# A change to a kernel

A Trainium2 kernel in raw Bass. Each change is traced through the code before it is run; then its result is given, and at the end why.

## The inputs

From the reference program:

~~~python
D_MODEL = 1024
BATCH = 1
SEQ = 512
DEPTH = 1
GRID_W = 64
CTX_LEN = 256
D_HYENA = 512
HYENA_ORDER = 2
FILTER_EMB = 33
FILTER_WIDTH = 64
FILTER_TARGET = 1e-2
FAST_DECAY_PCT = 0.3
SLOW_DECAY_PCT = 1.5
N_HEADS = 4
HEAD_DIM = 64
D_ATTN = N_HEADS * 2 * HEAD_DIM
ROPE_BASE = 10000.0
Q_BLOCK = 128
D_FF = ((8 * D_MODEL + 3 * 256 - 1) // (3 * 256)) * 256
EPS = 1e-6
OFF_Q = (HYENA_ORDER + 1) * D_HYENA
OFF_K = OFF_Q + D_ATTN
OFF_V = OFF_K + D_ATTN
OFF_G = OFF_V + D_ATTN
N_COLS = OFF_G + 2 * D_MODEL
DEPTH_2 = 2
N_MIXERS = 2
CHUNK = 128
GMLP_WIDTH = 2 * D_MODEL
GMLP_GROUPS = 8
GMLP_GROUP_DIM = GMLP_WIDTH // GMLP_GROUPS
FOX_HEAD_DIM = 64
FOX_HEADS = D_MODEL // FOX_HEAD_DIM
FOX_WIDTH = FOX_HEADS * FOX_HEAD_DIM
D_FF_2 = 4 * D_MODEL
N_GMLP = (DEPTH_2 + 1) // 2
N_FOX = DEPTH_2 // 2
RMS_EPS = 1e-6
LN_EPS = 1e-5
_drawn_inputs = setup_inputs
def setup_inputs(seed=0):
    out = dict(first_inputs(seed))
    for name, value in second_inputs(seed + 1).items():
        if name != "x":
            out[name + "_2"] = value
    return out
def setup_inputs(seed=0):
    import zlib
    import numpy as np
    out = dict(_drawn_inputs(seed))
    spreads = {}
    factors = {'g_mix_post': 2.955,
     'g_ffn_post': 3.081,
     'hy_conv_b': 8.0,
     'hy_f_b1': 3.416,
     'hy_f_b2': 2.826,
     'hy_f_freq': 8.0,
     'lambda_q1': 8.0,
     'lambda_k1': 8.0,
     'lambda_q2': 3.493,
     'att_subln_g': 4.174,
     'gmlp_ln_g_2': 7.426,
     'gmlp_ln_b_2': 7.322,
     'fox_q_g_2': 8.0,
     'fox_k_g_2': 8.0,
     'mix_norm_g_2': 3.221}
    for name, (base, spread) in spreads.items():
        noise = np.random.default_rng([zlib.crc32(name.encode()), seed]).standard_normal(out[name].shape)
        drawn = base * np.exp(spread * noise) if base else spread * noise
        out[name] = __import__('jax').numpy.asarray(drawn.astype(out[name].dtype))
    for name, factor in factors.items():
        out[name] = (out[name] * factor).astype(out[name].dtype)
    return out
~~~

## The kernel

This version passes the check below. Parts that the changes do not touch are left out, as marked.

~~~python
import math
from contextlib import ExitStack
import concourse.bass as bass
from concourse import mybir
F32 = mybir.dt.float32
F32R = mybir.dt.float32r
ALU = mybir.AluOpType
ACT = mybir.ActivationFunctionType
AX = mybir.AxisListType
P = 128
D = 1024
KD = D // P
L = 512
NT = L // P
CTX = 256
NKEY = L + CTX
KT = NKEY // P
HEADS = 4
HY = 512
HC = HY // P
FF = 2816
FC = FF // P
EPS = 1e-6
LN_EPS = 1e-5
LAM_INIT = 0.2
MAGIC = 12582912.0
RING = 4
ADA_T = 48
CTX_T = 16
CTX_POOL = ADA_T // RING
def ada_chunk(u):
    return u // RING if u % RING == 0 else CTX_POOL + u // RING * 3 + u % RING - 1
PHASES = [("hyena", 12, 12), ("qkv", 12, 12), ("mix", 24, 32), ("wout", 8, 8), ("gateup", 44, 44),
# ... lines 34 to 37 left out
TB, CB = {}, {}
# ... lines 39 to 43 left out
TILES = _t
COLS, NCOLS = {}, 0
# ... lines 46 to 51 left out
AFTER_POST = ["ffn_pre", "g_mix"]
NORMS = ["mix_pre", "ctx", "mix_post", "ffn_pre", "ffn_post", "g_mix", "mlp0", "fox", "mlp1"]
def build(nc, a):
    ctx = ExitStack()
    with ctx:
        def sb(name, shape, dt=F32):
            return ctx.enter_context(nc.sbuf_tensor(name, shape, dt))
        def sem(name):
            return ctx.enter_context(nc.semaphore(name))
        def overlay(start, specs):
            with ExitStack() as s:
                if start:
                    s.enter_context(nc.sbuf_tensor(f"gap_{specs[0][0]}", [P, start // 4], F32))
                return [s.enter_context(nc.sbuf_tensor(n, sh, dt)) for n, sh, dt in specs]
        KB = 1024
# ... lines 67 to 77 left out
        ident = sb("ident", [P, P])
# ... lines 79 to 86 left out
        tmp = [work[:, 2 + i, :] for i in range(2)]
# ... lines 88 to 91 left out
        HB = 0
        BIG = 32 * KB
# ... lines 94 to 98 left out
        Gr, Gs = [Gr0, Gr1], [Gs0, Gs1]
# ... lines 100 to 102 left out
            ("hd", [65, L], F32), ("targ", [64, L], F32), ("tn", [64, L], F32), ("fab", [P, 2, 2, HY], F32)])
        (hb,) = overlay(BIG + 8 * KB, [("hbias", [1, 2, HY], F32)])
        (prod,) = overlay(BIG + 83 * KB, [("ada_prod", [P, 2, D], F32)])
        (xsq,) = overlay(BIG, [("x_squares", [P, 2, L], F32)])
        Cm, Sm, n0, n1, x2T, uT, pad0, pad1 = overlay(BIG + 32 * KB, [
            ("c_half", [P, NT, HY], F32), ("s_half", [P, NT, HY], F32), ("n0", [P, NT, HY], F32),
            ("n1", [P, NT, HY], F32), ("x2T", [P, HC, L], F32), ("uT", [P, 8, L], F32),
            ("pad0", [P, L + 2], F32), ("pad1", [P, L + 2], F32)])
        pads = [pad0, pad1]
        (pw,) = overlay(BIG + 72 * KB, [("pointwise", [P, 2, 4, L], F32)])
        zhi, zlo, ohi, olo = overlay(BIG, [("z_hi", [P, HC, L], F32R), ("z_lo", [P, HC, L], F32R),
                                           ("o_hi", [P, HC, L], F32R), ("o_lo", [P, HC, L], F32R)])
        hch, hcl, qT, kT, vN, cxT, cosT, sinT, qe, r1, r2 = overlay(BIG + 16 * KB, [
            ("hc_hi", [P, KD, CTX], F32R), ("hc_lo", [P, KD, CTX], F32R), ("qT", [P, HEADS, L], F32),
            ("kT", [P, HEADS, NKEY], F32), ("vN", [P, HEADS, KT, P], F32), ("ctxT", [P, KD, CTX], F32),
            ("cosT", [P, L], F32), ("sinT", [P, L], F32), ("qe", [P, 2, NKEY], F32),
            ("r1", [P, L], F32), ("r2", [P, L], F32)])
        pp, aT = overlay(BIG + 64 * KB, [("pp", [P, 2, 2, NKEY], F32), ("aT", [P, KT, L], F32)])
        mxh, mxl, sgm, mt = overlay(BIG + 32 * KB, [("mixed_hi", [P, KD, L], F32R), ("mixed_lo", [P, KD, L], F32R),
# ... lines 122 to 137 left out
        with ExitStack() as s:
            bank = [s.enter_context(nc.psum_tensor(f"bank{i}", [P, L], F32)) for i in range(8)]
        acc, aux = bank[0:4], bank[4:8]
        with ExitStack() as s:
            sc0, sc1, trT = (s.enter_context(nc.psum_tensor(n, [P, 2 * L], F32)) for n in ("scores0", "scores1", "weightsT"))
# ... lines 143 to 150 left out
            "consts", "c_silu", "ada_ready", "lam_prod", "lam_mm", "lam_exp", "lam_ready"))
        f_mm, f_arg, f_sin, f_ab, f_eo, g_mm, g_used, f_e0, f_dec = (sem(n) for n in (
            "f_mm", "f_arg", "f_sin", "f_ab", "f_eo", "g_mm", "g_used", "f_e0", "f_dec"))
        nm_sq, nm_sum, nm_std, nm_rstd, nm_tmp, h_hi, h_lo, x_new = (sem(n) for n in (
            "nm_sq", "nm_sum", "nm_std", "nm_rstd", "nm_tmp", "h_hi_s", "h_lo_s", "x_new"))
        nm_ssq, nm_dsq, nm_used, x_squared, x_summed = (sem(n) for n in ("nm_ssq", "nm_dsq", "nm_used", "x_squared", "x_summed"))
        hy_pad, hy_conv, hy_tr, hy_nat = (sem(n) for n in ("hy_pad", "hy_conv", "hy_tr", "hy_nat"))
        hy_u, hy_pw, hy_y, hy_inv, hy_yd, hy_z, hy_zhi, hy_zlo = (sem(n) for n in (
            "hy_u", "hy_pw", "hy_y", "hy_inv", "hy_yd", "hy_z", "hy_zhi", "hy_zlo"))
        v_step = sem("v_step")
        x_sg, x_g1, x_gl, x_ln, log_done = (sem(n) for n in ("x_sg", "x_g1", "x_gl", "x_ln", "log_done"))
        d_crow = [sem(f"d_crow{i}") for i in range(2)]
        kv_ev, q_rot, q_done, v_tr, v_nat = (sem(n) for n in (
            "kv_ev", "q_rot", "q_done", "v_tr", "v_nat"))
        a_s, a_mx, a_p, a_cm, a_tr, a_ev, a_o, a_sq, a_ss, a_std, a_tmp, a_hi, a_lo, a_ch = (sem(n) for n in (
            "a_s", "a_mx", "a_p", "a_cm", "a_tr", "a_ev", "a_o", "a_sq", "a_ss", "a_std", "a_tmp", "a_hi", "a_lo", "a_ch"))
        m_sg, m_t, m_sum, m_hi, m_lo = (sem(n) for n in ("m_sg", "m_t", "m_sum", "m_hi", "m_lo"))
        o_ev = sem("o_ev")
        s_silu, s_prod, s_hi, s_lo, f_ev = (sem(n) for n in ("s_silu", "s_prod", "s_hi", "s_lo", "f_ev"))
# ... lines 170 to 179 left out
        def col(name, k=0, n=1, rows=P):
            return cols[0:rows, COLS[name] + k:COLS[name] + k + n]
        ACOL = {"mix_pre": 0, "ctx": 8, "mix_post": 16, "ffn_pre": 24, "ffn_post": 32}
        def adac(part, k, which=0):
            m = (part * KD + k) * 2 + which
            return ada[:, m:m + 1]
# ... lines 186 to 198 left out
        def fox_steps(engine, step):
            step(0, None, None, 0)
            step(1, 0, None, 1)
            with engine.Fori(0, 3) as j:
                step(j * 2 + 2, j * 2 + 1, j * 2, 0)
                step(j * 2 + 3, j * 2 + 2, j * 2 + 1, 1)
            step(None, 7, 6, 0)
            step(None, None, 7, 1)
        ATT_STEPS = HEADS * NT
        def att_col(n, m):
            return 8 + 8 * (n % 2) + 4 * m
        SUMMED = [n for n in NORMS[1:] if n not in AFTER_POST]
        EVAC = SUMMED[1:]
        POST = ["mix_post", "ffn_post"]
        PRE = [n for n in NORMS if n not in ("mix_post", "ffn_post")]
        block = ctx.enter_context(nc.Block())
        @block.sync
        def _(sp):
# ... lines 217 to 225 left out
            for s in range(RING):
                sp.dma_start(raw[s][:], a["w"][s:s + 1].rearrange("o p k n -> p (o k) n")).then_inc(w_landed[s], 16)
            sp.dma_start(C0[:], a["dft"][0]).then_inc(d_dft0, 16)
            sp.dma_start(S0[:], a["dft"][1]).then_inc(d_dft0, 16)
            with sp.Fori(1, ADA_T // RING) as i:
                for s in range(RING):
# ... lines 232 to 256 left out
            def ctx_product(j):
                g.wait_ge(w_landed[0], 16 * j + 16)
                if j >= 2:
                    g.wait_ge(c_sum, j - 1)
                g.tensor_tensor(cprod[j % 2][:], raw[0][:].rearrange("p k n -> p (k n)"), cvec[:, 1, :], ALU.mult).then_inc(c_prod, 1)
# ... lines 262 to 289 left out
        def _(act):
            A = nc.scalar.activation
            act.wait_ge(d_filt, 48)
            act.dma_start(ident[:], a["ident"]).then_inc(d_x, 16)
            act.dma_start(rot[:], a["rot"]).then_inc(d_x, 16)
            act.dma_start(cmask[:], a["cmask"]).then_inc(d_x, 16)
            def one(ap):
                return ap.rearrange("p (o n) -> p o n", o=1)
            def hi_split(v, s, first=False):
                act.wait_ge(w_landed[s], v * 4 + (16 * (ADA_T // RING) + 16 - 4 * s))
                if not first:
                    act.wait_ge(w_used, v - (RING - 1))
                A(whi[s][:], raw[s][:], ACT.Copy).then_inc(w_hi, 1)
            roots = [0]
            def inverse_root(out, mean_square, done, eps=0, scale=1.0, W=L):
                A(std[:, 0:W], mean_square, ACT.Ln, bias=epsc[:, eps:eps + 1], scale=scale).then_inc(log_done, 1)
                roots[0] += 1
                act.wait_ge(log_done, roots[0])
                A(out, std[:, 0:W], ACT.Exp, scale=-0.5).then_inc(done, 1)
            def roots_table():
                act.preload_act_table_set("natural_log_exp_and_others")
            def norm_act(name):
                W = norm_of(name)[5]
# ... lines 313 to 326 left out
            def norm_apply_act(name):
                n = PRE.index(name)
                _, _, sh, hi_, _, W = norm_of(name)
                for k in range(KD):
                    act.wait_ge(nm_tmp, n * KD + k + 1)
                    A(hi_[:, k, :], tmp[k % 2][:, 0:W], ACT.Identity, bias=sh(k)).then_inc(h_hi, 1)
            act.wait_ge(d_cols, 16)
            for j in range(2):
# ... lines 335 to 348 left out
            def ctx_sum(j):
                act.wait_ge(c_prod, j + 1)
                A(cprod[j % 2][:], cprod[j % 2][:], ACT.Copy, accum_out=ada[:, 2 * j + 1:2 * j + 2]).then_inc(c_sum, 1)
            for q in range(8):
                o, f = q // 4, q % 4
# ... lines 354 to 359 left out
                A(Gr[o][:, f, :], aux[2 * (q % 2)][:], ACT.Copy, scale=1.0 / HY)
                A(Gs[o][:, f, :], aux[2 * (q % 2) + 1][:], ACT.Copy, scale=1.0 / HY).then_inc(g_used, 1)
            act.dma_start(Cm[:], a["dft"][2]).then_inc(d_dft, 16)
            act.dma_start(Sm[:], a["dft"][3]).then_inc(d_dft, 16)
            norm_apply_act("mix_pre")
            for u in range(12):
# ... lines 366 to 370 left out
                if u == 0:
                    act.wait_ge(hy_pad, 1)
                if u >= 2:
                    act.wait_ge(hy_conv, u - 1)
                A(pads[u % 2][:, 1:L + 1], acc[u % 4][:], ACT.Copy).then_inc(c_free, 1)
            for c in range(8):
                act.wait_ge(hy_tr, c + 1)
                dst = n0 if c < 4 else n1
                A(dst[:, :, (c % 4) * P:(c % 4 + 1) * P], aux[c % 2][:].rearrange("p (t n) -> p t n", t=NT), ACT.Copy).then_inc(hy_nat, 1)
            for c in range(HC):
                act.wait_ge(hy_z, c + 1)
                A(zhi[:, c, :], tmp[c % 2][:], ACT.Copy).then_inc(hy_zhi, 1)
            act.wait_ge(hy_zlo, HC)
            act.dma_start(cxT[:], a["ctxT"]).then_inc(d_att, 16)
            act.dma_start(cosT[:], a["rope"][0]).then_inc(d_att, 16)
            act.dma_start(sinT[:], a["rope"][1]).then_inc(d_att, 16)
            def v_natural(h):
                act.wait_ge(v_tr, h + 1)
                A(vN[:, h, 0:4, :], aux[2][:].rearrange("p (t n) -> p t n", t=4), ACT.Copy)
                A(vN[:, h, 4:6, :], aux[3][:, 0:CTX].rearrange("p (t n) -> p t n", t=2), ACT.Copy).then_inc(v_nat, 1)
            for u in range(12):
                t = TB["qkv"] + u
# ... lines 393 to 396 left out
                if u >= 10:
                    act.wait_ge(v_tr, u - 9)
                A(qe[:, u % 2, 0:L], acc[t % 4][:], ACT.Copy).then_inc(c_free, 1)
                if u == 2:
                    norm_act("ctx")
                if u == 3:
                    norm_apply_act("ctx")
                if u >= 4:
                    A(kT[:, u - 4, L:NKEY] if u < 8 else qe[:, u % 2, L:NKEY], aux[u % 2][:, 0:CTX], ACT.Copy).then_inc(kv_ev, 1)
                if u >= 9:
                    v_natural(u - 9)
            v_natural(3)
            for n in range(ATT_STEPS + 4):
# ... lines 410 to 417 left out
                if 2 <= n < ATT_STEPS + 2:
# ... lines 419 to 422 left out
                    A(aT[:, 0:4, qi * P:(qi + 1) * P], trT[:, 0:L].rearrange("p (t n) -> p t n", t=4), ACT.Copy)
                    A(aT[:, 4:6, qi * P:(qi + 1) * P], trT[:, L:NKEY].rearrange("p (t n) -> p t n", t=2), ACT.Copy).then_inc(a_ev, 1)
                if n > NT:
                    h = (n - 2) // NT - 1
# ... lines 427 to 432 left out
                    if n % NT == 0 and h >= 0:
                        act.wait_ge(a_tmp, h + 1)
                        A(ohi[:, h, :], tmp[0][:], ACT.Copy).then_inc(a_hi, 1)
            act.wait_ge(a_tmp, HEADS)
            A(ohi[:, HEADS - 1, :], tmp[0][:], ACT.Copy).then_inc(a_hi, 1)
            act.preload_act_table(ACT.Sigmoid)
            with act.Fori(0, 2) as i:
                for jj in range(4):
# ... lines 441 to 448 left out
                    act.wait_ge(m_sum, i * 4 + (jj + 1))
                    A(mxh[:, bass.ds(i * 4 + jj, 1), :], one(mt[:, jj % 2, 0, :]), ACT.Copy).then_inc(m_hi, 1)
            roots_table()
            for u in range(8):
# ... lines 453 to 484 left out
            def g_u(i):
                for s in range(RING):
                    v = i * RING + (TB["g_in"] + 16 + s)
                    hi_split(v + 2, (s + 2) % RING)
                    act.wait_ge(w_used, v + 1)
                    A(guT[:, bass.ds(i * 4 + s, 1), :], acc[s][:].rearrange("p (o n) -> p o n", o=1), ACT.Gelu_apprx_tanh).then_inc(c_free, 1)
# ... lines 491 to 513 left out
            def mlp_up(i, base, nbase):
                for s in range(RING):
                    v = i * RING + (base + s)
                    hi_split(v + 2, (s + 2) % RING)
                    act.wait_ge(w_used, v + 1)
                    A(sq[s % 2][:], acc[s][:], ACT.Relu).then_inc(c_free, 1)
                    act.wait_ge(m_rsq, i * RING + (nbase + s + 1))
                    A(mh[:, bass.ds(i * 4 + s, 1), :], tmp[s % 2][:].rearrange("p (o n) -> p o n", o=1), ACT.Copy).then_inc(m_rhi, 1)
            def mlp(layer, last):
                for half in range(2):
                    n = layer * 2 + half
                    with act.Fori(0, 4) as i:
                        mlp_up(i, TB[f"up{layer}{'ab'[half]}"], n * 16)
                    b = TB[f"dn{layer}{'ab'[half]}"]
                    for v in range(b, b + 16):
                        if v + 2 < TILES:
                            hi_split(v + 2, (v + 2) % RING)
# ... lines 531 to 551 left out
            def fox_act(g, a_, b_, par):
# ... lines 553 to 557 left out
                def weights_out(pair, n):
                    e, qi = n // 4, n % 4
                    act.wait_ge(x_pt, pair * 8 + (n + 1))
                    A(fpT[:, e, 0:qi + 1, qi * P:(qi + 1) * P], aux[2][:, 0:(qi + 1) * P].rearrange("p (t n) -> p t n", n=P), ACT.Copy).then_inc(x_pe, 1)
                for n in range(8):
# ... lines 563 to 575 left out
                    if a_ is not None:
                        e, qi = n // 4, n % 4
                        W = (qi + 1) * P
# ... lines 579 to 605 left out
            def one_of(index):
                return bass.ds(index, 1)
# ... lines 608 to 618 left out
        def _(pe):
            mm = nc.tensor.matmul
            def tile(v, s, bank_, xh, xl, blocks=8, start=True, stop=True, last=True, first_block=0, free=None, last_in=None):
                pe.wait_ge(w_lo, v + 1)
                if free is not None:
                    pe.wait_ge(c_free, free)
                for k in range(blocks):
                    b = first_block + k
                    if last_in is not None and k == blocks - 1:
                        pe.wait_ge(*last_in)
                    m1 = mm(bank_, whi[s][:, b, :], xh[k], start=start and k == 0, stop=False)
                    mm(bank_, whi[s][:, b, :], xl[k], start=False, stop=False)
                    m1 = mm(bank_, wlo[s][:, b, :], xh[k], start=False, stop=stop and k == blocks - 1)
                if last:
                    m1.then_inc(w_used, 1)
            def chunks(t, n0, n1):
                return [t[:, k, :] for k in range(n0, n1)]
            def norm_pe(name):
                W = norm_of(name)[5]
                if name in AFTER_POST:
                    m = AFTER_POST.index(name)
                    for k in range(KD):
                        pe.wait_ge(nm_sq, m * KD + k + 1)
                        mm(aux[3][:], ones_d[:], sq[k % 2][:], start=k == 0, stop=k == KD - 1).then_inc(nm_used, 1)
                elif name == "mix_pre":
                    for k in range(KD):
                        pe.wait_ge(x_squared, k + 1)
                        mm(acc[3][:], ones_d[:], xsq[:, k % 2, :], start=k == 0, stop=k == KD - 1).then_inc(x_summed, 1)
                else:
                    pe.wait_ge(nm_ssq, (SUMMED.index(name) + 1) * KD)
                    mm(aux[3][:, 0:W], ones_d[:], ssq[:, 0:W], start=True, stop=True).then_inc(nm_sum, 1)
            def first_tiles(v, norm):
                n = PRE.index(norm)
                pe.wait_ge(w_lo, v + 2)
                for k in range(KD):
                    pe.wait_ge(h_lo, n * KD + k + 1)
                    for s in range(2):
                        mm(acc[s][:], whi[s][:, k, :], hh[:, k, :], start=k == 0, stop=False)
                        mm(acc[s][:], whi[s][:, k, :], hl[:, k, :], start=False, stop=False)
                        m1 = mm(acc[s][:], wlo[s][:, k, :], hh[:, k, :], start=False, stop=k == KD - 1)
                        if k == KD - 1:
                            m1.then_inc(w_used, 1)
            def first_group(name, norm):
                pe.wait_ge(c_free, CB[name])
                first_tiles(TB[name], norm)
                for s in range(2, 4):
                    tile(TB[name] + s, s, acc[s][:], *H)
            H = (chunks(hh, 0, KD), chunks(hl, 0, KD))
# ... lines 667 to 696 left out
            pe.wait_ge(g_used, 8)
            first_group("hyena", "mix_pre")
            for u in range(4, 12):
                tile(u, u % 4, acc[u % 4][:], *H, free=CB["hyena"] + u - 3)
            pe.wait_ge(d_x, 64)
            for c in range(8):
                pe.wait_ge(hy_conv, c + 1)
                if c >= 2:
                    pe.wait_ge(hy_nat, c - 1)
                for t in range(NT):
                    m1 = nc.tensor.transpose(aux[c % 2][:, t * P:(t + 1) * P], uT[:, c, t * P:(t + 1) * P], ident[:])
                m1.then_inc(hy_tr, 1)
            pe.wait_ge(hy_nat, 8)
            pe.wait_ge(d_dft, 32)
            pe.wait_ge(c_free, CB["qkv"])
            for o in range(2):
                if o:
                    pe.wait_ge(hy_yd, NT)
                for f in range(4):
                    if o * 4 + f >= 2:
                        pe.wait_ge(hy_pw, o * 4 + f - 1)
                    for r, mat in enumerate((Cm, Sm)):
                        for t in range(NT):
                            m1 = mm(aux[2 * (f % 2) + r][:], mat[:, t, f * P:(f + 1) * P], n0[:, t, :],
                                    start=t == 0, stop=t == NT - 1)
                    m1.then_inc(hy_u, 1)
                pe.wait_ge(hy_y, o * 4 + 4)
                for t in range(NT):
                    for r, (mat, y) in enumerate(((Cm, Gr[o]), (Sm, Gs[o]))):
                        for f in range(4):
                            lhs, rhs = (mat, y) if o == 0 else (y, mat)
                            m1 = mm(acc[t][:], lhs[:, f, t * P:(t + 1) * P], rhs[:, f, :],
                                    start=(r == 0 and f == 0), stop=(r == 1 and f == 3))
                    m1.then_inc(hy_inv, 1)
            def rotate(u):
                pe.wait_ge(c_free, CB["qkv"] + u + 1)
                if u:
                    pe.wait_ge(q_done, u)
                mm(aux[2][:], rot[:], qe[:, u % 2, 0:L], start=True, stop=True).then_inc(q_rot, 1)
            def v_transposes(h):
                pe.wait_ge(c_free, CB["qkv"] + h + 9)
                pe.wait_ge(kv_ev, h + 5)
                if h == 0:
                    pe.wait_ge(q_done, 8)
                else:
                    pe.wait_ge(v_nat, h)
                for t in range(KT):
                    b = aux[2] if t < 4 else aux[3]
                    m1 = nc.tensor.transpose(b[:, (t % 4) * P:(t % 4 + 1) * P], qe[:, h % 2, t * P:(t + 1) * P], ident[:])
                m1.then_inc(v_tr, 1)
            for u in range(12):
                v = TB["qkv"] + u
                if u < 4:
                    pe.wait_ge(hy_z, u + 1)
                tile(v, v % 4, acc[v % 4][:], *H, free=CB["qkv"] + u - 3, last=u < 4)
                if u >= 4:
                    if u == 4:
                        pe.wait_ge(h_lo, 2 * KD)
                    if u >= 6:
                        pe.wait_ge(kv_ev, u - 5)
                    for k in range(KD):
                        b = aux[u % 2][:, 0:CTX]
                        mm(b, whi[v % 4][:, k, :], hch[:, k, :], start=k == 0, stop=False)
                        mm(b, whi[v % 4][:, k, :], hcl[:, k, :], start=False, stop=False)
                        m1 = mm(b, wlo[v % 4][:, k, :], hch[:, k, :], start=False, stop=k == KD - 1)
                    m1.then_inc(w_used, 1)
                if u == 2:
                    norm_pe("ctx")
                if 1 <= u < 9:
                    rotate(u - 1)
                if u >= 9:
                    v_transposes(u - 9)
            v_transposes(3)
            pe.wait_ge(c_free, CB["mix"])
            pe.wait_ge(kv_ev, 8)
            pe.wait_ge(q_done, 8)
# ... lines 773 to 837 left out
            def g_in(i):
                for s in range(4):
                    tile(i * 4 + (TB["g_in"] + s), s, acc[s][:], *H, free=i * 4 + (CB["g_in"] + s - 3))
# ... lines 841 to 854 left out
            def spatial(c):
                pe.wait_ge(gvn, c + 1)
                if c >= 4:
                    pe.wait_ge(gta, c - 3)
                for t in range(NT):
                    m1 = mm(acc[c % 4][:, t * P:(t + 1) * P], vn[:, c % 2, t * P:(t + 1) * P], wsT[:, c // 2, :], start=True, stop=True)
                m1.then_inc(gsp, 1)
# ... lines 862 to 873 left out
            def wide(name, xh, xl, lo_done, count):
                with pe.Fori(0, 2) as i:
                    for cc in range(4):
                        for part in range(2):
                            tile(i * 8 + (TB[name] + 2 * cc + part), (2 * cc + part) % 4, acc[cc][:], chunks(xh, 8 * part, 8 * part + 8),
                                 chunks(xl, 8 * part, 8 * part + 8), start=part == 0, stop=part == 1,
                                 free=i * 4 + (CB[name] + cc - 3) if part == 0 else None,
                                 last_in=(lo_done, count) if cc == 0 and part == 1 else None)
            wide("g_out", ghi, glo, glos, 16)
            def mlp(layer):
                for half in range(2):
                    up, dn = f"up{layer}{'ab'[half]}", f"dn{layer}{'ab'[half]}"
                    if half == 0:
                        first_group(up, f"mlp{layer}")
                    with pe.Fori(1 if half == 0 else 0, 4) as i:
                        for s in range(4):
                            tile(i * 4 + (TB[up] + s), s, acc[s][:], *H, free=i * 4 + (CB[up] + s - 3),
                                 last_in=(c_free, CB[up]) if s == 0 else None)
                    n = 16 * (layer * 2 + half + 1)
                    pe.wait_ge(m_rlo, n - 1)
                    wide(dn, mh, ml, m_rlo, n)
# ... lines 895 to 908 left out
                def half(n):
                    s, part = n // 2, n % 2
                    if part == 0 and a_ is not None:
                        freed, count = ((x_qk, g * 2 - 1), (x_qk, g * 2), (x_vt, g), (x_gt, g))[s]
                        pe.wait_ge(freed, count)
                    if n == 6:
                        pe.wait_ge(x_std, g * 2 + 2)
                    tile(g * RING + (TB["fox"] + s), s, acc[s][:], chunks(hh, 4 * part, 4 * part + 4), chunks(hl, 4 * part, 4 * part + 4),
                         blocks=4, first_block=4 * part, start=part == 0, stop=part == 1, last=part == 1)
                def score(n):
                    e, qi = n // 4, n % 4
                    if n == 0:
                        pe.wait_ge(x_qk, a_ * 2 + 2)
                        pe.wait_ge(d_crow[ap_], a_ * 32 + (64 if ap_ == 0 else 32))
                    if n >= 2 or b_ is not None:
                        pe.wait_ge(x_p, a_ * 8 + (n - 1))
                    mm(aux[qi % 2][:, 0:(qi + 1) * P], qa[:, ap_, e, qi * P:(qi + 1) * P], ka[:, ap_, e, 0:(qi + 1) * P],
                       start=True, stop=True).then_inc(x_s, 1)
                def weights_t(pair, n):
                    e, qi = n // 4, n % 4
                    pe.wait_ge(x_pn, pair * 8 + (n + 1))
                    if n or b_ is not None:
                        pe.wait_ge(x_pe, pair * 8 + n)
                    for t in range(qi + 1):
                        m1 = nc.tensor.transpose(aux[2][:, t * P:(t + 1) * P], fp[:, qi % 2, t * P:(t + 1) * P], ident[:])
                    m1.then_inc(x_pt, 1)
                def out(pair, buf, e):
                    pe.wait_ge(x_pe, pair * 8 + (4 * e + 4))
                    r = slice(64 * e, 64 * e + 64)
                    for t in range(NT):
                        m1 = mm(aux[3][r, t * P:L], fvn[:, buf, t, r], fpT[:, e, t, t * P:L], start=t == 0, stop=t == NT - 1)
                    m1.then_inc(x_o, 1)
# ... lines 941 to 987 left out
        def _(v):
            V = nc.vector
            TT = V.tensor_tensor
            STT = V.scalar_tensor_tensor
            step = [0]
            def then(ins):
                step[0] += 1
                ins.then_inc(v_step, 1)
                v.wait_ge(v_step, step[0])
            def one(ap):
                return ap.rearrange("p (o n) -> p o n", o=1)
            def sum_squares(name):
                src, W = norm_of(name)[0], norm_of(name)[5]
                for k in range(KD):
                    if k == 0:
                        then(TT(ssq[:, 0:W], src[:, 0, 0:W], src[:, 0, 0:W], ALU.mult))
                        continue
                    then(TT(sq[0][:, 0:W], src[:, k, 0:W], src[:, k, 0:W], ALU.mult))
                    m1 = TT(ssq[:, 0:W], ssq[:, 0:W], sq[0][:, 0:W], ALU.add)
                    if k < KD - 1:
                        then(m1)
                m1.then_inc(nm_ssq, KD)
            def norm_dve(name):
                v.wait_ge(nm_std, NORMS.index(name) + 1)
            def norm_apply(name):
                n = PRE.index(name)
                src, g, sh, hi_, lo_, W = norm_of(name)
                def lo_of(k):
                    v.wait_ge(h_hi, n * KD + k + 1)
                    STT(out=lo_[:, k, :], in0=tmp[k % 2][:, 0:W], scalar=sh(k), in1=hi_[:, k, :].bitcast(F32), op0=ALU.add,
                        op1=ALU.subtract).then_inc(h_lo, 1)
                for k in range(KD):
                    if k >= 2:
                        lo_of(k - 2)
                        v.wait_ge(h_lo, n * KD + k - 1)
                    STT(out=tmp[k % 2][:, 0:W], in0=src[:, k, :], scalar=g(k), in1=rstd[:, 0:W], op0=ALU.mult, op1=ALU.mult).then_inc(nm_tmp, 1)
                lo_of(KD - 2)
                lo_of(KD - 1)
                v.wait_ge(h_lo, n * KD + KD)
            def residual(name):
                src, g = norm_of(name)[0:2]
                n = POST.index(name)
                for k in range(KD):
                    then(STT(out=tmp[k % 2][:], in0=src[:, k, :], scalar=g(k), in1=rstd[:], op0=ALU.mult, op1=ALU.mult))
                    TT(xT[:, k, :], xT[:, k, :], tmp[k % 2][:], ALU.add).then_inc(x_new, 1)
                v.wait_ge(x_new, (n + 1) * KD)
            V.memset(hd[64:65, :], 1.0)
# ... lines 1035 to 1065 left out
            for p in range(8):
# ... lines 1067 to 1071 left out
                TT(fab[:, p % 2, 0, :], aux[2 * (p % 2)][:], dec[:, t, :], ALU.mult)
                TT(fab[:, p % 2, 1, :], aux[2 * (p % 2) + 1][:], dec[:, 4 if t == 0 else t, :], ALU.mult).then_inc(f_dec, 1)
                v.wait_ge(f_dec, p + 1)
                TT(fO[:, t, o * HY:(o + 1) * HY], fab[:, p % 2, 0, :], fab[:, p % 2, 1, :], ALU.subtract).then_inc(f_odd, 1)
                if p == 0:
                    v.wait_ge(c_silu, 1)
# ... lines 1078 to 1097 left out
            for u in range(12):
                v.wait_ge(c_free, CB["hyena"] + u + 1)
                p = pads[u % 2]
                dst = uT[:, u, :] if u < 8 else x2T[:, u - 8, :]
                w = lambda tap: col("conv_w", tap * 12 + u)
                then(V.tensor_scalar(tmp[0][:], p[:, 0:L], w(0), col("conv_b", u), ALU.mult, ALU.add))
                then(STT(out=tmp[1][:], in0=p[:, 1:L + 1], scalar=w(1), in1=tmp[0][:], op0=ALU.mult, op1=ALU.add))
                STT(out=dst, in0=p[:, 2:L + 2], scalar=w(2), in1=tmp[1][:], op0=ALU.mult, op1=ALU.add).then_inc(hy_conv, 1)
            v.wait_ge(hy_nat, 8)
            def z_lo(c):
                v.wait_ge(hy_zhi, c + 1)
                TT(zlo[:, c, :], tmp[c % 2][:], zhi[:, c, :].bitcast(F32), ALU.subtract).then_inc(hy_zlo, 1)
            for o in range(2):
                for f in range(4):
                    v.wait_ge(hy_u, o * 4 + f + 1)
                    uc, us = aux[2 * (f % 2)][:], aux[2 * (f % 2) + 1][:]
                    gr, gs = Gr[o][:, f, :], Gs[o][:, f, :]
                    t = [pw[:, f % 2, n, :] for n in range(4)]
                    TT(t[0], gr, uc, ALU.mult)
                    TT(t[1], gs, us, ALU.mult)
                    TT(t[2], gs, uc, ALU.mult)
                    TT(t[3], gr, us, ALU.mult).then_inc(hy_pw, 1)
                    v.wait_ge(hy_pw, o * 4 + f + 1)
                    TT(gr, t[0], t[1], ALU.subtract)
                    TT(gs, t[2], t[3], ALU.add).then_inc(hy_y, 1)
                for t in range(NT):
                    v.wait_ge(hy_inv, o * 4 + t + 1)
                    if o == 0:
                        TT(n0[:, t, :], acc[t][:], n1[:, t, :], ALU.mult).then_inc(hy_yd, 1)
                    else:
                        if t >= 2:
                            z_lo(t - 2)
                            v.wait_ge(hy_zlo, t - 1)
                        TT(tmp[t % 2][:], acc[t][:], x2T[:, t, :], ALU.mult).then_inc(hy_z, 1)
            z_lo(2)
            z_lo(3)
            v.wait_ge(d_att, 48)
            sum_squares("ctx")
            for u in range(8):
                v.wait_ge(c_free, CB["qkv"] + u + 1)
                if u:
                    v.wait_ge(q_done, u)
                TT(r1[:], qe[:, u % 2, 0:L], cosT[:], ALU.mult)
                v.wait_ge(q_rot, u + 1)
                then(TT(r2[:], aux[2][:], sinT[:], ALU.mult))
                TT(qT[:, u, :] if u < 4 else kT[:, u - 4, 0:L], r1[:], r2[:], ALU.add).then_inc(q_done, 1)
                if u == 1:
                    v.wait_ge(q_done, 2)
                    norm_dve("ctx")
                    norm_apply("ctx")
            for n in range(ATT_STEPS + 4):
# ... lines 1149 to 1163 left out
                if n > NT:
                    h = (n - 3) // NT - 1
                    if n % NT == 3:
                        v.wait_ge(a_std, h + 1)
                        if h:
                            v.wait_ge(a_lo, h)
                        STT(out=tmp[0][:], in0=aux[2][:], scalar=small[:, 6:7], in1=rstd[:], op0=ALU.mult, op1=ALU.mult).then_inc(a_tmp, 1)
                    if n % NT == 0 and h >= 0:
                        v.wait_ge(a_hi, h + 1)
                        TT(olo[:, h, :], tmp[0][:], ohi[:, h, :].bitcast(F32), ALU.subtract).then_inc(a_lo, 1)
            v.wait_ge(a_hi, HEADS)
            TT(olo[:, HEADS - 1, :], tmp[0][:], ohi[:, HEADS - 1, :].bitcast(F32), ALU.subtract).then_inc(a_lo, 1)
            with v.Fori(0, 2) as i:
                for jj in range(4):
# ... lines 1178 to 1185 left out
                    TT(mxl[:, bass.ds(i * 4 + jj, 1), :], one(mt[:, b, 0, :]), mxh[:, bass.ds(i * 4 + jj, 1), :].bitcast(F32),
                       ALU.subtract).then_inc(m_lo, 1)
            def evacuate(name, dst, n_tiles, add=False, norm=None):
                if norm:
# ... lines 1190 to 1210 left out
            with v.Fori(0, FC // 2) as i:
                for p in range(2):
                    v.wait_ge(s_silu, i * 2 + (p + 1))
                    v.wait_ge(w_used, i * 4 + (TB["gateup"] + 2 * p + 2))
                    TT(tmp[p][:], sil[:, p, :], acc[2 * p + 1][:], ALU.mult).then_inc(c_free, 2)
                    v.wait_ge(s_hi, i * 2 + (p + 1))
                    TT(hidl[:, bass.ds(i * 2 + p, 1), :], one(tmp[p][:]), hidh[:, bass.ds(i * 2 + p, 1), :].bitcast(F32),
# ... lines 1218 to 1243 left out
            def g_lo(c):
                v.wait_ge(ghis, c + 1)
                TT(glo[:, c, :], gt[:, c % 2, 1, :], ghi[:, c, :].bitcast(F32), ALU.subtract).then_inc(glos, 1)
# ... lines 1247 to 1257 left out
            v.wait_ge(x_wfh, 1)
            TT(wfl[:], wf[:], wfh[:].bitcast(F32), ALU.subtract).then_inc(x_wfl, 1)
            norm_dve("mlp0")
            norm_apply("mlp0")
            def mlp(layer):
                for half in range(2):
                    n = 16 * (layer * 2 + half)
                    with v.Fori(0, 4) as i:
                        for s in range(4):
                            v.wait_ge(c_free, i * 4 + (CB[f"up{layer}{'ab'[half]}"] + s + 1))
                            TT(tmp[s % 2][:], sq[s % 2][:], sq[s % 2][:], ALU.mult).then_inc(m_rsq, 1)
                            v.wait_ge(m_rhi, i * 4 + (n + s + 1))
                            TT(ml[:, bass.ds(i * 4 + s, 1), :], one(tmp[s % 2][:]), mh[:, bass.ds(i * 4 + s, 1), :].bitcast(F32),
                               ALU.subtract).then_inc(m_rlo, 1)
                    evacuate(f"dn{layer}{'ab'[half]}", xT, 2, add=True, norm="fox" if layer == 0 and half == 1 else None)
            mlp(0)
# ... lines 1274 to 1284 left out
            def fox_dve(g, a_, b_, par):
                ap_ = 1 - par
                def head_out(pair, buf, e):
                    v.wait_ge(x_o, pair * 2 + (e + 1))
                    r = slice(64 * e, 64 * e + 64)
                    TT(fog[r, :], aux[3][r, :], fsg[r, buf, :], ALU.mult).then_inc(x_og, 1)
                def normalize(s):
                    rs = (std, rstd)[s]
                    v.wait_ge(x_std, g * 2 + (s + 1))
                    for e in range(2):
                        r = slice(64 * e, 64 * e + 64)
                        g_ = small[r, 7:8] if s == 0 else cols[r, COLS["k_g"]:COLS["k_g"] + 1]
                        m1 = STT(out=(qa, ka)[s][0:64, par, e, :], in0=acc[s][r, :], scalar=g_, in1=rs[r, :], op0=ALU.mult, op1=ALU.mult)
                    m1.then_inc(x_qk, 1)
                    v.wait_ge(x_qk, g * 2 + (s + 1))
                for n in range(8):
                    if a_ is not None:
                        e, qi = n // 4, n % 4
                        W = (qi + 1) * P
# ... lines 1304 to 1316 left out
                    if b_ is not None:
                        if n == 2:
                            head_out(b_, par, 1)
                        if n == 4:
                            v.wait_ge(x_hi, b_ + 1)
                            TT(fol[:, bass.ds(b_, 1), :], one(fog[:]), foh[:, bass.ds(b_, 1), :].bitcast(F32), ALU.subtract).then_inc(x_lo, 1)
                    if g is not None and n in (5, 6):
                        normalize(n - 5)
# ... lines 1325 to 1330 left out
            v.wait_ge(x_lo, 8)
            V.memset(tmp[1][:, 0:1], 0.0).then_inc(c_free, 32)
            evacuate("fox_out", xT, 1, add=True, norm="mlp1")
            norm_dve("mlp1")
            norm_apply("mlp1")
            mlp(1)
def _tables(np):
    k = np.arange(L) + 0.5
    s = np.arange(L)
    w = 2 * np.pi / (2 * L)
    dft = np.stack([np.cos(w * np.outer(s, k)), np.sin(w * np.outer(s, k)),
                    np.cos(w * np.outer(s + 0.5, k)), np.sin(w * np.outer(s + 0.5, k))])
    dft = dft.reshape(4, NT, P, L).transpose(0, 2, 1, 3)
    bands = 16
    t = np.linspace(0.0, 1.0, L)
    ang = np.outer(np.linspace(1e-4, bands - 1, bands), 2 * np.pi / L * s)
    z = np.concatenate([t[None], np.cos(ang), -np.sin(ang)])
    deltas = np.abs(np.linspace(math.log(1e-2) / 1.5, math.log(1e-2) / 0.3, HY))
    dec = np.exp(-np.outer(t, deltas)).reshape(NT, P, HY)
    back = dec[0].copy()
    back[0] = 0.0
    dec = np.concatenate([dec, back[None]]).transpose(1, 0, 2)
# ... lines 1353 to 1365 left out
def _blocks(np, w):
    k, m = w.shape
    return w.reshape(k // P, P, m // P, P).transpose(2, 1, 0, 3)
# ... lines 1369 to 1396 left out
    def wide(name, m):
        b = ADA_T + TB[name]
        w[b:b + 16:2] = m[:, :, :8]
        w[b + 1:b + 16:2] = m[:, :, 8:]
# ... lines 1401 to 1403 left out
        for half in range(2):
# ... lines 1405 to 1413 left out
    def put(name, v, off=0, rows=P):
        v = np.asarray(v).reshape(-1, rows).T
        cols[:rows, COLS[name] + off:COLS[name] + off + v.shape[1]] = v
# ... lines 1417 to 1435 left out
    def chunked(m):
        return np.ascontiguousarray(m.T.reshape(-1, P, m.shape[0]).transpose(1, 0, 2))
# ... lines 1438 to 1446 left out
def kernel(**inputs):
# ... lines 1448 to 1454 left out
    for n, v in arrays.items():
        given[f"in_{n}"] = np.ascontiguousarray(v)
        args[n] = nc.dram_tensor(f"in_{n}", v.shape, F32, kind="ExternalInput").ap()
    args["scratch"] = nc.dram_tensor("scratch", (2, 16, L), F32, kind="Internal").ap()
    args["out"] = nc.dram_tensor("out", (P, KD, L), F32, kind="ExternalOutput").ap()
# ... lines 1460 to 1463 left out
~~~

## The check

Each version is built for the chip and then run in the instruction-level simulator with its race detector on. The run must end, and the outputs must be finite and agree with the reference within bounds. A version can fail by a data race, a semaphore race, a deadlock, NaN or inf, wrong values, a read of memory that it has not written, or a refusal by the build. The simulator fills memory that was never written with NaN and refuses most reads of bytes that still belong to an earlier tile.

## Change 1, to the kernel above

~~~diff
--- before.py
+++ after.py
@@ -109,6 +109,8 @@
             ("n1", [P, NT, HY], F32), ("x2T", [P, HC, L], F32), ("uT", [P, 8, L], F32),
             ("pad0", [P, L + 2], F32), ("pad1", [P, L + 2], F32)])
         pads = [pad0, pad1]
+        fwd = [m[:, 0:2, :].rearrange("p a (b k) -> p (a b) k", b=2) for m in (Cm, Sm)]
+        inv = [m[:, 2:4, :] for m in (Cm, Sm)]
         (pw,) = overlay(BIG + 72 * KB, [("pointwise", [P, 2, 4, L], F32)])
         zhi, zlo, ohi, olo = overlay(BIG, [("z_hi", [P, HC, L], F32R), ("z_lo", [P, HC, L], F32R),
                                            ("o_hi", [P, HC, L], F32R), ("o_lo", [P, HC, L], F32R)])
@@ -157,6 +159,7 @@
         hy_pad, hy_conv, hy_tr, hy_nat = (sem(n) for n in ("hy_pad", "hy_conv", "hy_tr", "hy_nat"))
         hy_u, hy_pw, hy_y, hy_inv, hy_yd, hy_z, hy_zhi, hy_zlo = (sem(n) for n in (
             "hy_u", "hy_pw", "hy_y", "hy_inv", "hy_yd", "hy_z", "hy_zhi", "hy_zlo"))
+        hy_odd = sem("hy_odd")
         v_step = sem("v_step")
         x_sg, x_g1, x_gl, x_ln, log_done = (sem(n) for n in ("x_sg", "x_g1", "x_gl", "x_ln", "log_done"))
         d_crow = [sem(f"d_crow{i}") for i in range(2)]
@@ -377,6 +380,13 @@
                 act.wait_ge(hy_tr, c + 1)
                 dst = n0 if c < 4 else n1
                 A(dst[:, :, (c % 4) * P:(c % 4 + 1) * P], aux[c % 2][:].rearrange("p (t n) -> p t n", t=NT), ACT.Copy).then_inc(hy_nat, 1)
+            for n in range(4):
+                act.wait_ge(hy_u, n + 1)
+                if n:
+                    act.wait_ge(hy_y, n)
+                for r in range(2):
+                    m1 = A(pw[:, 1, r, :], (aux, acc)[n % 2][2 * r + 1][:], ACT.Copy)
+                m1.then_inc(hy_odd, 1)
             for c in range(HC):
                 act.wait_ge(hy_z, c + 1)
                 A(zhi[:, c, :], tmp[c % 2][:], ACT.Copy).then_inc(hy_zhi, 1)
@@ -703,8 +713,9 @@
                 pe.wait_ge(hy_conv, c + 1)
                 if c >= 2:
                     pe.wait_ge(hy_nat, c - 1)
+                split = uT[:, c, :].rearrange("p (n two) -> p two n", two=2)
                 for t in range(NT):
-                    m1 = nc.tensor.transpose(aux[c % 2][:, t * P:(t + 1) * P], uT[:, c, t * P:(t + 1) * P], ident[:])
+                    m1 = nc.tensor.transpose(aux[c % 2][:, t * P:(t + 1) * P], split[:, t // 2, (t % 2) * P:(t % 2 + 1) * P], ident[:])
                 m1.then_inc(hy_tr, 1)
             pe.wait_ge(hy_nat, 8)
             pe.wait_ge(d_dft, 32)
@@ -712,21 +723,27 @@
             for o in range(2):
                 if o:
                     pe.wait_ge(hy_yd, NT)
-                for f in range(4):
-                    if o * 4 + f >= 2:
-                        pe.wait_ge(hy_pw, o * 4 + f - 1)
-                    for r, mat in enumerate((Cm, Sm)):
-                        for t in range(NT):
-                            m1 = mm(aux[2 * (f % 2) + r][:], mat[:, t, f * P:(f + 1) * P], n0[:, t, :],
-                                    start=t == 0, stop=t == NT - 1)
+                for f in range(2):
+                    banks = (aux, acc)[f]
+                    for r in range(2):
+                        for odd in range(2):
+                            for t in range(2):
+                                m1 = mm(banks[2 * r + odd][:], fwd[r][:, 2 * odd + t, f * P:(f + 1) * P], n0[:, 2 * odd + t, :],
+                                        start=t == 0, stop=t == 1)
                     m1.then_inc(hy_u, 1)
-                pe.wait_ge(hy_y, o * 4 + 4)
+                pe.wait_ge(hy_pw, 2 * o + 1)
+                pe.wait_ge(hy_y, 2 * o + 2)
                 for t in range(NT):
-                    for r, (mat, y) in enumerate(((Cm, Gr[o]), (Sm, Gs[o]))):
-                        for f in range(4):
-                            lhs, rhs = (mat, y) if o == 0 else (y, mat)
-                            m1 = mm(acc[t][:], lhs[:, f, t * P:(t + 1) * P], rhs[:, f, :],
-                                    start=(r == 0 and f == 0), stop=(r == 1 and f == 3))
+                    for odd in (t // 2,) if o == 0 else range(2):
+                        for f in range(2):
+                            for r, y in enumerate((Gr[o], Gs[o])):
+                                v = y[:, 2 * odd + f, :]
+                                if o == 0:
+                                    m1 = mm(aux[t][:], inv[r][:, f, t * P:(t + 1) * P], v, start=r == 0 and f == 0, stop=r == 1 and f == 1)
+                                else:
+                                    half = slice(odd * L // 2, (odd + 1) * L // 2)
+                                    m1 = mm(aux[t][:, half], v[:, t * P:(t + 1) * P], inv[r][:, f, half],
+                                            start=r == 0 and f == 0, stop=r == 1 and f == 1)
                     m1.then_inc(hy_inv, 1)
             def rotate(u):
                 pe.wait_ge(c_free, CB["qkv"] + u + 1)
@@ -746,8 +763,6 @@
                 m1.then_inc(v_tr, 1)
             for u in range(12):
                 v = TB["qkv"] + u
-                if u < 4:
-                    pe.wait_ge(hy_z, u + 1)
                 tile(v, v % 4, acc[v % 4][:], *H, free=CB["qkv"] + u - 3, last=u < 4)
                 if u >= 4:
                     if u == 4:
@@ -760,6 +775,8 @@
                         mm(b, whi[v % 4][:, k, :], hcl[:, k, :], start=False, stop=False)
                         m1 = mm(b, wlo[v % 4][:, k, :], hch[:, k, :], start=False, stop=k == KD - 1)
                     m1.then_inc(w_used, 1)
+                if u == 1:
+                    pe.wait_ge(hy_z, HC)
                 if u == 2:
                     norm_pe("ctx")
                 if 1 <= u < 9:
@@ -1107,28 +1124,41 @@
             def z_lo(c):
                 v.wait_ge(hy_zhi, c + 1)
                 TT(zlo[:, c, :], tmp[c % 2][:], zhi[:, c, :].bitcast(F32), ALU.subtract).then_inc(hy_zlo, 1)
+            U, T = [pw[:, 0, n, :] for n in range(4)], [pw[:, 1, n, :] for n in range(4)]
             for o in range(2):
-                for f in range(4):
-                    v.wait_ge(hy_u, o * 4 + f + 1)
-                    uc, us = aux[2 * (f % 2)][:], aux[2 * (f % 2) + 1][:]
-                    gr, gs = Gr[o][:, f, :], Gs[o][:, f, :]
-                    t = [pw[:, f % 2, n, :] for n in range(4)]
-                    TT(t[0], gr, uc, ALU.mult)
-                    TT(t[1], gs, us, ALU.mult)
-                    TT(t[2], gs, uc, ALU.mult)
-                    TT(t[3], gr, us, ALU.mult).then_inc(hy_pw, 1)
-                    v.wait_ge(hy_pw, o * 4 + f + 1)
-                    TT(gr, t[0], t[1], ALU.subtract)
-                    TT(gs, t[2], t[3], ALU.add).then_inc(hy_y, 1)
+                for f in range(2):
+                    v.wait_ge(hy_u, o * 2 + f + 1)
+                    ce, se = (aux, acc)[f][0][:], (aux, acc)[f][2][:]
+                    v.wait_ge(hy_odd, o * 2 + f + 1)
+                    TT(U[0], ce, T[0], ALU.add)
+                    TT(U[3], ce, T[0], ALU.subtract)
+                    TT(U[1], se, T[1], ALU.add)
+                    TT(U[2], se, T[1], ALU.subtract).then_inc(hy_pw, 1)
+                    v.wait_ge(hy_pw, o * 2 + f + 1)
+                    for half in range(2):
+                        gr, gs = Gr[o][:, 2 * half + f, :], Gs[o][:, 2 * half + f, :]
+                        uc, us = U[2 * half], U[2 * half + 1]
+                        TT(T[0], gr, uc, ALU.mult)
+                        TT(T[1], gs, us, ALU.mult)
+                        TT(T[2], gs, uc, ALU.mult)
+                        then(TT(T[3], gr, us, ALU.mult))
+                        TT(uc, T[0], T[1], ALU.subtract)
+                        then(TT(us, T[2], T[3], ALU.add))
+                    TT(Gr[o][:, f, :], U[0], U[3], ALU.add)
+                    TT(Gs[o][:, f, :], U[1], U[2], ALU.add)
+                    TT(Gr[o][:, 2 + f, :], U[0], U[3], ALU.subtract)
+                    TT(Gs[o][:, 2 + f, :], U[1], U[2], ALU.subtract).then_inc(hy_y, 1)
+                    v.wait_ge(hy_y, o * 2 + f + 1)
                 for t in range(NT):
                     v.wait_ge(hy_inv, o * 4 + t + 1)
                     if o == 0:
-                        TT(n0[:, t, :], acc[t][:], n1[:, t, :], ALU.mult).then_inc(hy_yd, 1)
+                        TT(n0[:, t, :], aux[t][:], n1[:, t, :], ALU.mult).then_inc(hy_yd, 1)
                     else:
                         if t >= 2:
                             z_lo(t - 2)
                             v.wait_ge(hy_zlo, t - 1)
-                        TT(tmp[t % 2][:], acc[t][:], x2T[:, t, :], ALU.mult).then_inc(hy_z, 1)
+                        natural = [ap.rearrange("p (n two) -> p two n", two=2) for ap in (tmp[t % 2], x2T[:, t, :])]
+                        TT(natural[0], aux[t][:].rearrange("p (two n) -> p two n", two=2), natural[1], ALU.mult).then_inc(hy_z, 1)
             z_lo(2)
             z_lo(3)
             v.wait_ge(d_att, 48)
@@ -1338,9 +1368,16 @@
     k = np.arange(L) + 0.5
     s = np.arange(L)
     w = 2 * np.pi / (2 * L)
-    dft = np.stack([np.cos(w * np.outer(s, k)), np.sin(w * np.outer(s, k)),
-                    np.cos(w * np.outer(s + 0.5, k)), np.sin(w * np.outer(s + 0.5, k))])
-    dft = dft.reshape(4, NT, P, L).transpose(0, 2, 1, 3)
+    k = np.concatenate([k[:L // 2], k[:L // 2 - 1:-1]])
+    tok = np.concatenate([s[::2], s[1::2]]) + 0.5
+    dft = []
+    for f in (np.cos, np.sin):
+        dft.append(f(w * np.outer(s, k)).reshape(NT, P, L).transpose(1, 0, 2))
+    for f in (np.cos, np.sin):
+        half = f(w * np.outer(tok, k[:L // 2]))
+        dft.append(np.concatenate([half.reshape(NT, P, L // 2).transpose(1, 0, 2).reshape(P, 2, L),
+                                   half.T.reshape(2, P, L).transpose(1, 0, 2)], axis=1))
+    dft = np.stack(dft)
     bands = 16
     t = np.linspace(0.0, 1.0, L)
     ang = np.outer(np.linspace(1e-4, bands - 1, bands), 2 * np.pi / L * s)
~~~

### Trace

1. The hunks in order.
- Views `fwd` ([P,4,256], first half of `Cm`/`Sm`) and `inv` ([P,2,512], second half).
- New semaphore `hy_odd`.
- ACT: four steps copy banks 1 and 3 of `aux` or `acc` into `pw[:, 1, 0:2]`.
- PE: transposes read `uT` de-interleaved.
- PE: forward uses `aux` for f=0 and `acc` for f=1; inverse writes `aux[t]`.
- PE: the per-tile `hy_z` waits in qkv go; one `hy_z >= 4` wait at u=1.
- DVE: butterfly through `U`, `T` in `pw`; products read `aux[t]`.
- `_tables`: `k` reordered, `dft[2:4]` repacked.

2. Counts. `hy_u`, `hy_odd`, `hy_pw`, `hy_y` each rise once per step n=2o+f, total 4. The largest waits are `hy_u` 4, `hy_odd` 4, `hy_y` 4, `hy_pw` 4. `hy_inv` still reaches 8. ACT step n needs `hy_u` n+1 and `hy_y` n; DVE step n needs `hy_odd` n+1. Step 2 needs `hy_yd` 4 on PE, which DVE gives after step 1 and `hy_inv`. No cycle forms.

3. ACT writing `T[0:2]`. Is DVE done with them? `act.wait_ge(hy_y, n)` follows DVE's last use in step n-1, and those `T` reads retire at `then(TT(us, T[2], T[3], ALU.add))`. For n=0, `pw` at BIG+72..88 KB covers `uT` (72..88). PE waited `hy_nat` 8 before raising `hy_u`, so all transposes have read `uT`. DVE reads `T` only after `hy_odd`.

4. Bank sharing in the forward pass. ACT reads banks 1 and 3, DVE reads banks 0 and 2 of the same set. The Trainium skill, PSUM, forbids two engines on one bank and quadrant, reads included; these are different banks, and DVE starts after `hy_odd` anyway. PE writes `acc` while ACT and DVE read `aux`.
- o=0: `aux[0:2]` freed by `hy_nat` 8; `acc` by `c_free >= CB["qkv"]`.
- o=1, f=0: `aux[0..3]` last read by the `hy_yd` products; `pe.wait_ge(hy_yd, NT)`.
- o=1, f=1: `acc` last read in step 1; PE already waited `hy_y` 2.

5. Inverse. `hy_y >= 2o+2` covers DVE's reads of `aux[0]`, `aux[2]`, and through `hy_odd` ACT's reads of `aux[1]`, `aux[3]`. `Gr`, `Gs` are written before that increment. DVE reads `aux[t]` after `hy_inv` o*4+t+1 while PE writes `aux[t+1]`. For o=1 one bank holds two groups: columns 0:256 run four matmuls start to stop, then columns 256:512 start. The second start clears bits, not data, and the first group is finished, so both halves survive.

6. DVE against itself. `U` writes are fenced by `v.wait_ge(hy_pw, ...)` before `T[0]` is overwritten and `U` read. `then(TT(T[3]...))` fences products before `uc`, `us` are rewritten; `then(TT(us...))` fences before half 1 and before the final four. `v.wait_ge(hy_y, ...)` fences `U` before the next step. The final four read `U` and write separate `Gr`/`Gs` chunks. Each op has at most one PSUM input and starts at partition 0.

7. Removed `hy_z` waits. qkv tiles u=0,1 write `acc`, last read in step 3; PE waited `hy_y` 4. First `aux` writes: at u=1 `pe.wait_ge(hy_z, HC)` comes ahead of `rotate(0)` into `aux[2]`; `norm_pe("ctx")` into `aux[3]` at u=2 and `aux[0]` at u=4 follow it. `hy_z` 4 needs `hy_zlo` 2, hence ACT's `zhi` loop, which sits after the `hy_odd` loop and needs nothing from qkv. `zhi` over `Gr`: for c=0 `hy_z` 1 needs only `hy_inv` 5, while the inverse for t=1..3 still reads `Gr[1]`, `Gs[1]`. The addresses of `Gr0..Gs1` are left out (lines 94 to 98). The old code read the same four chunks at the same points under the same semaphores, and `Gr[0]`, `Gs[0]` reads end at `hy_inv` 4, so the change adds no earlier write there. `cxT`, `qe` writes on ACT still follow `hy_zlo` 4.

8. Layouts. `split[:, t//2, ...]` gives chunks 0,1 = even tokens, 2,3 = odd tokens, matching `tok`; the operand is [128,128] with step 2 along the free dimension, element-aligned fp32. `n0` and `n1` share that order. `half` is [512,256]; reshaped to [P,4,256] then [P,2,512], which `(a b) k` undoes: chunk 2*odd+t. `half.T` gives [P,2,512]: frequency chunk f by `tok`. Each table is [P,4,512]; the stack is uniform. `k[:255:-1]` is indices 511..256, 256 values, so chunk 2+f position j holds k' = 512 - k of chunk f position j. The filter spectra take this column order from `dft[0:2]`; their matmuls are left out (lines 667 to 696).

9. Forward symmetry. With angle θ = π(s+0.5)k/512, θ' = π(s+0.5) - θ. cos θ' = (-1)^s sin θ and sin θ' = (-1)^s cos θ. So uc(k) = Ce+Co, us(k) = Se+So, uc(k') = Se-So, us(k') = Ce-Co. Banks are 2r+odd: Ce, Co, Se, So. ACT puts Co in `T[0]`, So in `T[1]`. Then `U[0]`=Ce+Co, `U[1]`=Se+So, `U[2]`=Se-So, `U[3]`=Ce-Co. Half 1 takes uc=`U[2]`, us=`U[3]`. All four agree.

10. Products keep the old form: yr = gr·uc - gs·us, ys = gs·uc + gr·us. After both halves `U` = yr(k), ys(k), yr(k'), ys(k').

11. Inverse symmetry. out[s] sums cos θ·yr(k) + sin θ·ys(k) + (-1)^s (sin θ·yr(k') + cos θ·ys(k')). Even tokens: cos takes `U[0]+U[3]`, sin takes `U[1]+U[2]`, stored in chunk f. Odd tokens take the differences, chunk 2+f. The code stores exactly these. Does step f=0 overwrite filter data of f=1? It writes chunks 0 and 2; f=1 reads 1 and 3. They stay apart.
- o=0: t=0,1 use odd=0, t=2,3 odd=1; `inv[r][:, f, t*P:...]` selects the same `tok` chunk; output [tokens, 512 channels] times `n1[:, t]`.
- o=1: lhsT is `v[:, t*P:...]` (channel chunk t), rhs 256 tokens of one parity; bank holds [even | odd].

12. Final product. `aux[t]` as [P,2,256] lines up with `x2T` and `tmp` viewed `(n two) -> two n`, so `tmp` returns to natural token order and all 512 elements are written. `natural` calls `.rearrange` on `tmp[t % 2]` itself; `tmp` is `work[:, 2 + i, :]`, already a sliced access pattern. On PE, `v = y[...]` is a local that the qkv loop reassigns as an integer before use.

13. Weighing. Counts balance, every bank handover has a wait, and both symmetries match the old transform. What remains rests on left-out lines: filter matmuls and `Gr` placement. The riskiest new access is `rotate(0)` writing `aux[2]` that the o=1 products read, closed by `pe.wait_ge(hy_z, HC)` at u=1; next is ACT overwriting `T`, closed by `act.wait_ge(hy_y, n)`. The forecast is a pass.

Verdict before the run: it passes the check (chance of passing: 85 in 100).

### Result

The version passed the check.

## Why change 1 passed

A near version was refused by the build:

~~~text
AssertionError: tensor_tensor: in0 and in1 cannot both be in PSUM; an instruction reads at most one non-scalar input from PSUM (copy one to SBUF first)
  line 1488, in kernel: build(nc, args)
  line 996, in build: @block.vector
  line 1124, in _: TT(U[0], ce, co, ALU.add)
~~~

From that version to this one:

~~~diff
--- before.py
+++ after.py
@@ -160,4 +160,5 @@
         hy_u, hy_pw, hy_y, hy_inv, hy_yd, hy_z, hy_zhi, hy_zlo = (sem(n) for n in (
             "hy_u", "hy_pw", "hy_y", "hy_inv", "hy_yd", "hy_z", "hy_zhi", "hy_zlo"))
+        hy_odd = sem("hy_odd")
         v_step = sem("v_step")
         x_sg, x_g1, x_gl, x_ln, log_done = (sem(n) for n in ("x_sg", "x_g1", "x_gl", "x_ln", "log_done"))
@@ -380,4 +381,11 @@
                 dst = n0 if c < 4 else n1
                 A(dst[:, :, (c % 4) * P:(c % 4 + 1) * P], aux[c % 2][:].rearrange("p (t n) -> p t n", t=NT), ACT.Copy).then_inc(hy_nat, 1)
+            for n in range(4):
+                act.wait_ge(hy_u, n + 1)
+                if n:
+                    act.wait_ge(hy_y, n)
+                for r in range(2):
+                    m1 = A(pw[:, 1, r, :], (aux, acc)[n % 2][2 * r + 1][:], ACT.Copy)
+                m1.then_inc(hy_odd, 1)
             for c in range(HC):
                 act.wait_ge(hy_z, c + 1)
@@ -1121,9 +1129,10 @@
                 for f in range(2):
                     v.wait_ge(hy_u, o * 2 + f + 1)
-                    ce, co, se, so = (b[:] for b in (aux, acc)[f])
-                    TT(U[0], ce, co, ALU.add)
-                    TT(U[3], ce, co, ALU.subtract)
-                    TT(U[1], se, so, ALU.add)
-                    TT(U[2], se, so, ALU.subtract).then_inc(hy_pw, 1)
+                    ce, se = (aux, acc)[f][0][:], (aux, acc)[f][2][:]
+                    v.wait_ge(hy_odd, o * 2 + f + 1)
+                    TT(U[0], ce, T[0], ALU.add)
+                    TT(U[3], ce, T[0], ALU.subtract)
+                    TT(U[1], se, T[1], ALU.add)
+                    TT(U[2], se, T[1], ALU.subtract).then_inc(hy_pw, 1)
                     v.wait_ge(hy_pw, o * 2 + f + 1)
                     for half in range(2):
~~~

The tightest place is the even/odd butterfly on the vector engine. The forward pass leaves four sums in four PSUM banks, `banks[2 * r + odd]`: Ce, Co, Se, So. The butterfly must add and subtract them in pairs.

The near version did this directly, `TT(U[0], ce, co, ALU.add)`, with both inputs in PSUM, and the build refused it: "in0 and in1 cannot both be in PSUM". The rule stands in the message and in the Trainium skill, PSUM: a VectorE instruction takes at most one tensor input from PSUM; given two, trn2 reads the second as zeros with no error.

The passing version has ScalarE copy banks 1 and 3 to SBUF, `A(pw[:, 1, r, :], (aux, acc)[n % 2][2 * r + 1][:], ACT.Copy)`, so `TT(U[0], ce, T[0], ALU.add)` reads one PSUM bank and one SBUF tile.

The copy brings three new waits, each closing an ordering. `act.wait_ge(hy_u, n + 1)` puts it after the matmuls. `v.wait_ge(hy_odd, o * 2 + f + 1)` puts the butterfly after it. `act.wait_ge(hy_y, n)` keeps the next copy off `T[0]`, `T[1]` until the previous step has used them as scratch. No run without these waits is shown, and the simulator pass settles nothing about the chip.

The trace in hindsight. Step 6 decided it: "Each op has at most one PSUM input", with steps 3, 4 and 5 closing the orderings of the copy. The trace did not name this as the copy's purpose and ranked `rotate(0)` as the riskier access.

The counts of step 2 hold: the largest wait on `hy_pw` is DVE's `o * 2 + f + 1` = 4, and the other counts also recount correctly. 

Step 7 rested on left-out lines for the placement of `Gr`/`Gs` under `zhi` and on the old code's timing; step 8 on the left-out filter matmuls. The pass settles both for the simulator only.

To carry over. When a change combines two matmul results on VectorE, check that each instruction has at most one tensor input in PSUM. If a staging copy into SBUF is added, check its waits on the producer, on the consumer and on the last reader of the reused buffer.
